# A change to a kernel

A Trainium2 kernel in raw Bass. Each change is traced through the code before it is run; then its result is given, and at the end why.

## The inputs

From the reference program:

~~~python
D_MODEL = 1024
BATCH = 1
SEQ = 512
DEPTH = 1
HEAD_DIM = 64
GRID_W = 64
NA_HEADS = 8
NA_WIN_ROWS = 8
NA_WIN_COLS = 16
NA_QCOL_BLOCK = 16
NA_KCOL_BLOCK = NA_QCOL_BLOCK + NA_WIN_COLS
DIL_CONFIGS = ((128, 1), (512, 4), (2048, 16))
DIL_HEADS_PER_GROUP = 4
DIL_N_GROUPS = len(DIL_CONFIGS)
DIL_QBLOCK = 64
ROT_DIM = HEAD_DIM // 4
ROPE_THETA = 500000.0
NA_WIDTH = NA_HEADS * HEAD_DIM
DIL_WIDTH = DIL_N_GROUPS * DIL_HEADS_PER_GROUP * HEAD_DIM
DIL_OUT_WIDTH = DIL_HEADS_PER_GROUP * HEAD_DIM
IN_WIDTH = 3 * NA_WIDTH + 3 * DIL_WIDTH + 2 * D_MODEL
PEER_HEADS = 8
PEER_NKEYS = 128
PEER_NEXPERTS = PEER_NKEYS * PEER_NKEYS
PEER_QDIM = 256
PEER_TOPK = 16
PEER_CHUNK = 256
PLE_DIM = 256
RMS_EPS = 1e-6
DEPTH_2 = 2
CHUNK = 64
N_EVEN = (DEPTH_2 + 1) // 2
N_ODD = DEPTH_2 // 2
DIFF_HEADS = 4
DIFF_HEAD_DIM = 64
DIFF_V_DIM = 2 * DIFF_HEAD_DIM
DIFF_WIDTH = DIFF_HEADS * DIFF_V_DIM
Q_BLOCK = 128
POOL_WINDOWS = (2, 4, 8, 16)
POOL_GROUPS = len(POOL_WINDOWS)
def setup_inputs(seed=0):
    out = dict(first_inputs(seed))
    for name, value in second_inputs(seed + 1).items():
        if name != "x":
            out[name + "_2"] = value
    return out
def setup_inputs(seed=0):
    import zlib
    import numpy as np
    out = dict(_drawn_inputs(seed))
    spreads = {}
    factors = {'qk_norm_dil': 2.931,
     'norm_ple': 3.419,
     'norm_final_2': 8.08,
     'ab_lambda_2': 3.387,
     'ab_subln_2': 5.201,
     'gla_b_gk_2': 3.288,
     'gla_norm_2': 27.522,
     'norm_ffn_2': 3.887}
    for name, (base, spread) in spreads.items():
        noise = np.random.default_rng([zlib.crc32(name.encode()), seed]).standard_normal(out[name].shape)
        drawn = base * np.exp(spread * noise) if base else spread * noise
        out[name] = jnp.asarray(drawn.astype(out[name].dtype))
    for name, factor in factors.items():
        out[name] = (out[name] * factor).astype(out[name].dtype)
    return out
~~~

## The kernel

This version passes the check below. Parts that the changes do not touch are left out, as marked.

~~~python
from contextlib import ExitStack
import concourse.bass as bass
from concourse import mybir
import numpy as np
F32 = mybir.dt.float32
F32R = mybir.dt.float32r
U32 = mybir.dt.uint32
I32 = mybir.dt.int32
ACT = mybir.ActivationFunctionType
ALU = mybir.AluOpType
AX = mybir.AxisListType
P = 128
T = 512
D = 1024
DC = D // P
TT = T // P
EPS = 1e-6
HD = 64
RING = 4
NEG = -1e30
GW, GR = 64, 8
NB_COLS, NB_WIN = 16, 32
NA_BLOCKS = GW // NB_COLS
# ... lines 24 to 30 left out
LAM_INIT = 0.8 - 0.6 * 1.0
CH = P
# ... lines 33 to 35 left out
GH = 4
# ... lines 37 to 45 left out
T_V = T_U + 128
T_PLE = T_V + 128
T_AB = T_PLE + 10
T_ABO = T_AB + 16
T_F0 = T_ABO + 8
T_GLA = T_F0 + 64
T_GLO = T_GLA + 24
# ... lines 53 to 61 left out
W_GLA = W_F0 + 32
W_F1 = W_GLA + 32
H_MIX = 8
# ... lines 65 to 71 stand in the diff
X_AB = X_PLE + DC
X_F0 = X_AB + 4 * DC
# ... lines 74 to 80 stand in the diff
C_SUBLN = 68
C_POOL = 69
C_BGK = 73
# ... lines 84 to 87 left out
M_ID, M_D, M_256, M_128, M_64, M_ROT = range(6)
WHOLE = [T_GATE + 3 * o + 2 for o in range(DC)] + [T_PLE, T_PLE + 5]
# ... lines 90 to 105 left out
def constants():
    f = np.float32
    mats = np.zeros((P, 6, P), f)
# ... lines 109 to 112 left out
    half = np.arange(P) // HD
# ... lines 114 to 152 left out
def program(nc, a, out, gates):
    with ExitStack() as ctx:
        sems = {}
        def S(name):
            if name not in sems:
                sems[name] = ctx.enter_context(nc.semaphore(name))
            return sems[name]
        def sb(name, shape, dt=F32):
            return ctx.enter_context(nc.sbuf_tensor("s_" + name, shape, dt))
# ... lines 162 to 165 left out
        xT = sb("xT", [P, DC, T])
        hS = sb("hS", [P, 2, DC, T], F32R)
        ring_at = nc.sbuf_base
        ring = sb("ring", [P, RING, DC, P])
        rhigh = sb("rhigh", [P, RING, DC, P], F32R)
        mats = sb("mats", [P, 6, P])
        small = sb("small", [P, C_END])
        sq = sb("sq", [P, 2, T])
# ... lines 174 to 179 stand in the diff
        pb = ctx.enter_context(nc.psum_tensor("pb", [P, 8, 512], F32))
        rlow = over(ring_at, 0, [P, RING, DC, P], F32R)
        def mat(n):
            return mats[:, n, :]
        def col(c):
            return small[:, c:c + 1]
        class Area:
            def __init__(self, at=0):
                self.at = at
            def take(self, *dims, dt=F32):
                size = int(np.prod(dims))
                if dt is F32R:
                    v = over(arena_at, self.at, [P, *dims], dt)
                    self.at += size
                    return v[tuple(slice(None) for _ in range(len(dims) + 1))]
                v = arena[:, self.at:self.at + size]
                self.at += size
                assert self.at <= ARENA, self.at
                if dt is not F32:
                    v = v.bitcast(dt)
                if len(dims) == 1:
                    return v
                names = "abcd"[:len(dims)]
                left = " ".join(names)
                return v.rearrange(f"p ({left}) -> p {left}", **dict(zip(names[1:], dims[1:])))
# ... lines 205 to 229 left out
        mS = Area(0).take(2, DC, T, dt=F32R)
        B = Area(2 * DC * T)
        sig = B.take(2, 2, T)
        mt = B.take(2, 2, T)
# ... lines 234 to 239 stand in the diff
        qh = C2.take(2, 2, T)
        ssb = C2.take(PH, 8, P)
        sbk = C2.take(8, P)
# ... lines 243 to 262 left out
        C.at = at_ch
        va_in = C.take(4, T)
# ... lines 265 to 271 stand in the diff
        dq = F.take(4, T)
        dk = F.take(4, T)
        dv = F.take(4, T)
# ... lines 275 to 287 left out
        G = Area()
        lq = G.take(GH, T)
        lk = G.take(GH, T)
        lv = G.take(TT, D)
        at_sg = G.at
        lg = G.take(DC, T)
# ... lines 294 to 305 left out
        gkl = G.take(T)
# ... lines 307 to 316 left out
        def _(sp):
# ... lines 318 to 322 left out
                    sp.wait_ge(S("tile_done"), n - RING + 1)
# ... lines 324 to 383 left out
            def out_tile(g, j, r):
                n = T_V + 16 * j + r
                sp.wait_ge(S("tile_done"), g * 16 + (n - RING + 1))
                src = a["ev"][bass.ds(g * 16 + (16 * j + r // 8 * 8), 8), :, r % 8, :]
                sp.dma_start(ring[:, n % RING, :, :], src.rearrange("k p o -> p k o"))\
                    .then_inc(S(f"w{n % RING}"), 16)
# ... lines 390 to 397 left out
            with sp.Fori(0, 7) as g:
                for r in range(16):
# ... lines 400 to 405 stand in the diff
                     .rearrange("k p o -> p k o"))
                if r < 4:
# ... lines 408 to 415 stand in the diff
            sp.dma_start(poolc, a["c_pool"].partition_broadcast(P)).then_inc(S("pool_in"), 16)
            sp.dma_start(poolw, a["poolw"]).then_inc(S("pool_in"), 16)
            sp.dma_start(diffm, a["c_diff"]).then_inc(S("diff_in"), 16)
            tiles(T_AB + 8, T_AB + 24, W_AB + 8)
# ... lines 420 to 423 left out
            ffn(0, T_F0)
            tiles(T_GLA, T_GLA + 8, W_GLA)
            sp.wait_ge(S("x_upd"), X_F0)
# ... lines 427 to 432 left out
            for c in range(DC):
                sp.wait_ge(S("final_done"), c + 1)
                sp.dma_start(out[:, c, :], xT[:, c, :]).then_inc(S("stored"), 16)
            sp.wait_ge(S("stored"), 16 * DC)
        @block.gpsimd
        def _(gp):
            def split(s, n, g=0, step=0):
                gp.wait_ge(S("w_high"), g * step + rounded(n))
                gp.tensor_tensor(rlow[:, s, :, :], ring[:, s, :, :], rhigh[:, s, :, :].bitcast(F32),
                                 ALU.subtract).then_inc(S("w_split"), 1)
            def splits(n0, n1):
                turns = (n1 - n0) // RING
                if turns > 1:
                    with gp.Fori(0, turns) as g:
                        for n in range(n0, n0 + RING):
                            split(n % RING, n, g, RING)
                    n0 += turns * RING
                for n in range(n0, n1):
                    split(n % RING, n)
            def keep(n):
                gp.wait_ge(S(f"w{n % RING}"), 16 * (n // RING + 1))
                gp.wait_ge(S("w_split"), n)
                gp.sem_inc(S("w_split"), 1)
            splits(0, T_GATE)
            for o in range(DC):
                splits(T_GATE + 3 * o, T_GATE + 3 * o + 2)
                keep(T_GATE + 3 * o + 2)
            splits(T_OUT, T_QUERY)
            splits(T_QUERY, T_PLE)
            for half in range(2):
                keep(T_PLE + 5 * half)
                splits(T_PLE + 5 * half + 1, T_PLE + 5 * half + 5)
            splits(T_AB, T_ABO)
# ... lines 466 to 473 stand in the diff
                    gp.tensor_copy(d2[:, 0:w], src[:, 0:w])
                    gp.tensor_tensor(d2[:, w:T], src[:, w:T], src[:, 0:T - w], ALU.add).then_inc(S("pool_a"), 1)
                    n += 1
                    gp.wait_ge(S("pool_a"), n)
                    src = d2
                gp.tensor_tensor(src, src, poolc[:, gi, :], ALU.mult).then_inc(S("pool_b"), 1)
                gp.wait_ge(S("pool_b"), gi + 1)
                gp.tensor_tensor(du[:, gi, :], src, du[:, gi, :], ALU.subtract).then_inc(S("pooled"), 1)
# ... lines 482 to 488 stand in the diff
            gp.wait_ge(S("lg_scaled"), 8)
            for c in range(NCH):
                gp.wait_ge(S("lo_copied"), c + 1)
                v = loT[:, :, c * CH:(c + 1) * CH]
                gp.tensor_tensor(v, v, lg[:, :, c * CH:(c + 1) * CH], ALU.mult).then_inc(S("lo_gated"), 1)
            splits(T_GLO + RING, T_END)
        @block.tensor
        def _(pe):
            mm = pe.matmul
            def three(dst, a_high, a_low, b_high, b_low, start, stop):
                mm(dst, a_high, b_high, start=start, stop=False)
                mm(dst, a_high, b_low, start=False, stop=False)
                return mm(dst, a_low, b_high, start=False, stop=stop)
            def slot(n):
# ... lines 503 to 510 stand in the diff
                mm(pb[:, MS_BANK[k], :], mat(M_D), sq[:, 1, :], start=False, stop=True).then_inc(S("sq_used"), 1)
            def norm_first():
                for c in range(DC):
# ... lines 514 to 519 stand in the diff
                    if hwait is not None:
                        pe.wait_ge(S("h_done"), hwait + c + 1)
                    m = three(pb[:, bank, :], rhigh[:, w, c, :], rlow[:, w, c, :], h[:, 0, c, :], h[:, 1, c, :],
                              c == 0, c == DC - 1)
                m.then_inc(S("tile_done"), 1)
            def by_token(dst, n, tokens, h=(hS[:, 0, :, :], hS[:, 1, :, :])):
                slot(n)
                slot(n + 1)
                s0 = n % RING
                dst = dst.rearrange("p (s o) -> p s o", o=P)
                for c in range(DC):
                    m = three(dst, h[0][:, c, tokens], h[1][:, c, tokens], rhigh[:, s0:s0 + 2, c, :],
                              rlow[:, s0:s0 + 2, c, :], c == 0, c == DC - 1)
                return m
            def tokens_of(t):
                return slice(t * P, (t + 1) * P)
            pe.wait_ge(S("consts"), 32)
            norm_first()
            for i in range(22):
                if i < 20:
                    if i >= 3:
                        pe.wait_ge(S("qk_normed"), max(i - 3, 1))
                    linear(T_QKNA + i, QK_BANK[i % 4], hwait=0 if i == 0 else None)
# ... lines 543 to 569 left out
                pe.sem_inc(S("tile_done"), 2)
# ... lines 571 to 634 left out
            def dil_out(s):
                u, h = divmod(s, 4)
                dst = pb[(h % 2) * HD:(h % 2 + 1) * HD, 6 + s % 2, 0:P]
# ... lines 638 to 657 left out
                m.then_inc(S("tile_done"), 1)
# ... lines 659 to 664 left out
            for i in range(PH + 1):
                if i < PH:
                    for half in range(2):
                        if i >= 2:
                            pe.wait_ge(S("q_copied"), 2 * (i - 2) + half + 1)
                        linear(T_QUERY + 2 * i + half, (0, 6)[i % 2] + half,
                               hwait=H_NORM[1] if i == 0 and half == 0 else None)
# ... lines 672 to 691 left out
                m.then_inc(S("tile_done"), 1)
# ... lines 693 to 701 left out
                m.then_inc(S("tile_done"), 1)
# ... lines 703 to 706 left out
            for n in range(3):
                for t in range(TT):
                    src = (choice[:, n, t, :] if n < 2 else
# ... lines 710 to 715 left out
            for t in range(T):
# ... lines 717 to 721 left out
                mm(pb[:, 4 + (t // 4) % 4, (t % 4) * P:(t % 4 + 1) * P], oh2[:, t // 8 % 2, t % 8, :],
# ... lines 723 to 726 left out
                up(T_U + k, k)
            pe.wait_ge(S("gb_copied"), T // 4)
# ... lines 729 to 774 stand in the diff
                i, h = divmod(s, 4)
                for e in range(2):
                    m = mm(pb[:, (s % 2) * 2 + e, 0:(i + 1) * P], dq[e * HD:(e + 1) * HD, h, i * P:(i + 1) * P],
                           dk[e * HD:(e + 1) * HD, h, 0:(i + 1) * P], start=True, stop=True)
# ... lines 779 to 796 left out
            def project(h):
                pe.wait_ge(S("pooled"), h + 1)
                mm(pb[:, POOL_BANK[h], :], poolw[:, h, :], du[:, h, :], start=True, stop=True).then_inc(S("pool_mm"), 1)
            def turn_block(i):
                pe.wait_ge(S("do_scaled"), i + 1)
                for h in range(4):
                    m = pe.transpose(pb[:, i, h * P:(h + 1) * P], dot[:, i, h * P:(h + 1) * P], mat(M_ID))
                m.then_inc(S("do_turned"), 1)
            def abo_half(o, chunks):
                w = slot(T_ABO + o)
                for c in chunks:
                    if o == 0 and c >= 4:
                        pe.wait_ge(S("h_done"), H_CAT + c - 3)
# ... lines 810 to 816 stand in the diff
            for i in range(3):
                turn_block(i)
# ... lines 819 to 824 left out
            pe.wait_ge(S("h_done"), H_CAT + 8)
            for o in range(DC):
                if o < 4:
                    abo_half(o, range(4)).then_inc(S("tile_done"), 1)
                else:
                    pe.wait_ge(S("x_upd"), X_PLE + o - 3)
                    linear(T_ABO + o, o)
            def ffn(k, layer, t0, x0):
                for i, (kind, j) in enumerate(ffn_tiles()):
                    if i == 3:
                        pe.wait_ge(S("std_done"), k + 1)
                    if i == 0:
                        linear(t0, 0, h=hF, hwait=H_NORM[k])
                        norm(k)
                    elif kind == "u":
                        up(t0 + i, 128 + 32 * layer + j, h=hF)
# ... lines 841 to 851 stand in the diff
                          c == 0, c == DC - 1)
            m.then_inc(S("gk_low"), 1)
            for n in range(4 * TT):
                if n >= 4:
                    pe.wait_ge(S("lv_copied"), n - 3)
                by_token(pb[:, 4 + (n + 1) % 4, 0:2 * P], T_GLA + 8 + 2 * (n // TT), tokens_of(n % TT))\
                    .then_inc(S("lv_done"), 1)
                if n == 0:
                    pe.wait_ge(S("gkl_copied"), 1)
                    pe.wait_ge(S("l_copied"), 8)
# ... lines 862 to 864 left out
                if n % TT == TT - 1:
                    pe.wait_ge(S("lv_done"), n + 1)
                    pe.sem_inc(S("tile_done"), 2)
# ... lines 868 to 934 left out
            def glo_half(o, half):
                w = slot(T_GLO + o)
                at = slice(half * 2 * CH, (half + 1) * 2 * CH)
                for c in range(DC):
                    if half == 0:
                        pe.wait_ge(S("h_done"), H_LO + 2)
                    elif c % 2 == 0:
                        pe.wait_ge(S("h_done"), H_LO + 5 + c // 2)
                    m = three(pb[:, o, at], rhigh[:, w, c, :], rlow[:, w, c, :], hS[:, 0, c, at], hS[:, 1, c, at],
                              c == 0, c == DC - 1)
                if half == 1:
                    m.then_inc(S("tile_done"), 1)
# ... lines 947 to 949 left out
            for o in range(DC):
                if o < 4:
                    glo_half(o, 1)
                else:
                    pe.wait_ge(S("x_upd"), X_F0 + o - 3)
                    linear(T_GLO + o, o % 4)
            ffn(6, 1, T_F1, X_GLA)
            norm(7)
        @block.scalar
# ... lines 959 to 965 stand in the diff
                for m in range(made[0], n + 1):
                    if m not in WHOLE:
                        part(m % RING, 16 * (m // RING + 1))
                made[0] = max(made[0], n + 1)
            def part(s, count):
                sc.wait_ge(S(f"w{s}"), count)
                sc.activation(rhigh[:, s, :, :], ring[:, s, :, :], ACT.Copy).then_inc(S("w_high"), 1)
            def square(k, c, x_before):
                sc.wait_ge(S("x_upd"), x_before - 7 + c)
                if c >= 3:
# ... lines 976 to 981 stand in the diff
            def highs(k):
                for c in range(DC):
                    high(H_NORM[k] + c, hS[:, 0, c, :], sq[:, c % 2, :])
            sc.wait_ge(S("x_in"), 16)
            sc.wait_ge(S("consts"), 32)
            for c in range(DC):
                if c >= 2:
                    sc.wait_ge(S("sq_used"), c - 1)
                sc.activation(sq[:, c % 2, :], xT[:, c, :], ACT.Square).then_inc(S("sq_done"), 1)
            sc.wait_ge(S("sq_used"), 8)
            sc.activation(std[:, 0, :], pb[:, MS_BANK[0], :], ACT.Sqrt, bias=eps).then_inc(S("std_done"), 1)
            parts(2)
            highs(0)
            for i in range(21):
                if i < 20:
                    parts(T_QKNA + i + 3)
                    sc.wait_ge(S("tile_done"), T_QKNA + i + 1)
# ... lines 999 to 1001 left out
                if i >= 1:
# ... lines 1003 to 1009 left out
                    sc.activation(std[:, j % 2, :], pb[:, 2 + j % 2, :], ACT.Sqrt,
                                  bias=col(C_EPS + 1) if query else eps,
                                  scale=64.0 if query else 1.0).then_inc(S("qk_std"), 1)
# ... lines 1013 to 1019 left out
            for n in range(5 * TT):
# ... lines 1021 to 1024 left out
                dst = (vd12[:, t, h:h + 2 * P] if n < 2 * TT else va[:, t, h:h + 2 * P] if n < 4 * TT
# ... lines 1026 to 1051 left out
            def dil_pt(s):
                src = pb[:, 4:6, :].rearrange("p b n -> p (b n)")[:, 0:768]
# ... lines 1054 to 1059 left out
                        sc.wait_ge(S("tile_done"), T_GATE + 3 * o + e + 1)
# ... lines 1061 to 1075 left out
                        sc.wait_ge(S("tile_done"), T_QUERY + 2 * i + half + 1)
# ... lines 1077 to 1089 left out
                sc.wait_ge(S("tile_done"), T_U + k + 1)
# ... lines 1091 to 1108 left out
            for q in range(T // 4):
# ... lines 1110 to 1114 left out
                src = pb[:, 4 + q % 4, :].rearrange("p (t i) -> p i t", i=P)
                sc.activation(gbuf[:, b % 2, :, t0:t0 + 4], src, ACT.Copy).then_inc(S("gb_copied"), 1)
# ... lines 1117 to 1124 left out
            with sc.Fori(0, 7) as g:
                for r in range(16):
                    if r % 8 == 0:
                        sc.wait_ge(S("tile_done"), g * 16 + (T_V + r))
                    act_high(8 + r, (r // 8 + 1) % 2, r % 8, g, 16)
                    m = T_V + r + 3
                    part(m % RING, g * 64 + 16 * (m // RING + 1))
            made[0] = T_V + 115
            for r in range(112, NK):
                if r < 120:
                    if r == 112:
                        sc.wait_ge(S("tile_done"), T_V + r)
# ... lines 1137 to 1157 stand in the diff
                    sc.wait_ge(S("e_act"), e - 1)
                    sc.activation(std[:, j % 2, :], ga[:, j % 2, :], ACT.Square).then_inc(S("e_raw"), 1)
                    if k >= 1:
                        act_high(e - 1, j // 8 % 2, k - 1)
# ... lines 1162 to 1194 stand in the diff
                    parts(T_AB + 15)
                if i >= 6 and i % 4 == 2:
                    parts(T_ABO + i // 4 - 1)
                if i >= 4 and i % 4 == 0:
                    j = i // 4 - 1
                    sc.wait_ge(S("tile_done"), T_AB + 12 + j + 1)
                    sc.activation(du[:, j, :], pb[:, 7, :], ACT.Copy).then_inc(S("d_copied"), 1)
# ... lines 1202 to 1212 left out
            def root(s0, s1):
                sc.wait_ge(S("do_sq"), s1)
                sc.activation(st3[:, s0:s1], st3[:, s0:s1], ACT.Sqrt, bias=col(C_EPS + 2),
                              scale=1.0 / (P * (1.0 - LAM_INIT) ** 2)).then_inc(S("do_std"), 1)
# ... lines 1217 to 1227 left out
            def high_pool(h):
                sc.wait_ge(S("pool_mm"), h + 1)
                sc.activation(hS[:, 0, 4 + h, :], pb[:, POOL_BANK[h], :], ACT.Identity, scale=col(C_POOL + h))\
                    .then_inc(S("h_high"), 1)
# ... lines 1232 to 1237 left out
            for i in range(4):
                sc.wait_ge(S("do_turned"), i + 1)
                sc.activation(hS[:, 0, 0:4, i * P:(i + 1) * P], pb[:, i, :].rearrange("p (h t) -> p h t", t=P),
                              ACT.Identity, scale=col(C_SUBLN)).then_inc(S("h_high"), 1)
            def ffn(k, layer, t0, x0, x_next):
                norm_plain(k, x0, t0)
# ... lines 1244 to 1258 stand in the diff
                    w = LEVELS[n]
                    buf = (lqs, lks)[side][:, (n + 1) % 2, :].rearrange("p (n two w) -> p n two w", two=2, w=w)
                    v = buf[:, :, 1 - side, :]
                    sc.activation(v, v, ACT.Exp).then_inc(S("lev_exp"), 1)
            parts(T_GLA + 11)
            sc.wait_ge(S("la_a"), 1)
            for h in range(GH):
                sc.activation(lz[:, h, :], pb[:, h, :], ACT.Abs, bias=col(C_BGK + h)).then_inc(S("lz_a"), 1)
            sc.wait_ge(S("lz_a"), 4)
            lzf = lz.rearrange("p h t -> p (h t)")
            sc.activation(lzf, lzf, ACT.Exp, scale=-1.0).then_inc(S("lz_a"), 1)
            sc.wait_ge(S("lz_a"), 5)
            sc.activation(lzf, lzf, ACT.Ln, bias=col(C_EPS + 3)).then_inc(S("lz_c"), 1)
            for n in range(4 * TT):
                if n % TT == 0:
# ... lines 1274 to 1280 stand in the diff
                    sc.activation(lks[:, 0, :], lks[:, 0, :], ACT.Exp).then_inc(S("lkd_exp"), 1)
                    sc.activation(ebl, lb.rearrange("p h (c w) -> p (h c) w", w=CH)[:, :, CH - 1], ACT.Exp)\
# ... lines 1283 to 1285 left out
            parts(T_GLA + 18)
            sc.wait_ge(S("lkt_turned"), 1)
            sc.activation(lkt.rearrange("p t h k -> p (t h k)"),
                          pb[:, 0:4, :].rearrange("p b n -> p (b n)"), ACT.Copy).then_inc(S("lkt_copied"), 1)
            for n in range(NL + 1):
                if n + 1 < NL:
                    level_exp(n + 1)
                sc.wait_ge(S("tile_done"), T_GLA + 16 + n + 1)
                sc.activation(lg[:, n, :], pb[:, 6 + n % 2, :], ACT.Copy).then_inc(S("lg_copied"), 1)
# ... lines 1295 to 1302 stand in the diff
            def high_piece(i):
                c, n0, n1 = pieces[i]
                at = slice(c * CH, (c + 1) * CH)
                high(H_LO + i, hS[:, 0, n0:n1, at], loT[:, n0:n1, at])
            for c in range(NCH):
                src = pb[:, c % 2 * 6:c % 2 * 6 + 2, :].rearrange("p b (v i) -> p (b v) i", i=CH)
# ... lines 1309 to 1311 left out
                sc.activation(lsq, src, ACT.Square).then_inc(S("lo_sq"), 1)
                sc.activation(loT[:, :, c * CH:(c + 1) * CH], src, ACT.Copy).then_inc(S("lo_copied"), 1)
# ... lines 1314 to 1316 left out
                sc.activation(rstd[:, c % 2, :], pb[:, 4 + c % 2, :], ACT.Sqrt, bias=eps).then_inc(S("lo_std"), 1)
# ... lines 1318 to 1324 left out
        def _(ve):
            def norm(k):
                ve.wait_ge(S("std_done"), k + 1)
                ve.reciprocal(rstd[:, 0, :], std[:, 0, :]).then_inc(S("rstd_done"), 1)
                ve.wait_ge(S("rstd_done"), k + 1)
                if k == 7:
                    for c in range(DC):
                        ve.scalar_tensor_tensor(xT[:, c, :], xT[:, c, :], col(C_GAIN + 8 * k + c), rstd[:, 0, :],
                                                ALU.mult, ALU.mult).then_inc(S("final_done"), 1)
                    return
                split(H_NORM[k],
# ... lines 1336 to 1341 stand in the diff
                    ve.wait_ge(S("sq_added"), 6 * (k - 1) + c - 1)
                ve.tensor_tensor(sq_sum, sq_sum, sq[:, c % 2, :], ALU.add).then_inc(S("sq_added"), 1)
            def split(h0, write, tmp, chunk, dst):
                for c in range(DC + 1):
                    if c < DC:
                        if c >= 2:
                            ve.wait_ge(S("h_done"), h0 + c - 1)
                        write(c, tmp[:, c % 2, :]).then_inc(S("h_raw"), 1)
                    if c >= 1:
                        ve.wait_ge(S("h_high"), h0 + c)
                        ve.tensor_tensor(dst[:, 1, chunk(c - 1), :], tmp[:, (c - 1) % 2, :],
                                         dst[:, 0, chunk(c - 1), :].bitcast(F32), ALU.subtract).then_inc(S("h_done"), 1)
            norm(0)
            ve.wait_ge(S("rope_in"), 16)
            for i in range(22):
                if i < 20:
                    ve.wait_ge(S("qk_std"), i + 1)
                    if i == 0:
                        ve.wait_ge(S("h_done"), 8)
                    ve.reciprocal(rstd[:, i % 2, :], std[:, i % 2, :]).then_inc(S("qk_rstd"), 1)
# ... lines 1362 to 1364 left out
                    raw, rs = pb[:, QK_BANK[i % 4], :], rstd[:, i % 2, :]
                    if i < 4:
                        raw, rs = (v.rearrange("p (r j w) -> p r j w", j=NA_BLOCKS, w=NB_COLS) for v in (raw, rs))
# ... lines 1368 to 1431 left out
            def na_outp(s):
# ... lines 1433 to 1435 left out
                dst = naT[:, c, :].rearrange("p (r w) -> p r w", w=GW)[:, :, j * NB_COLS:(j + 1) * NB_COLS]
# ... lines 1437 to 1459 left out
                ve.wait_ge(S("tile_done"), T_GATE + 3 * o + 3)
# ... lines 1461 to 1472 left out
                ve.wait_ge(S("tile_done"), T_OUT + o + 1)
# ... lines 1474 to 1584 left out
            def add_down(n, x, g=0, step=0):
                ve.wait_ge(S("tile_done"), g * step + (n + 1))
                ve.wait_ge(S("x_upd"), g * step + (x - 7))
# ... lines 1588 to 1599 left out
            for r in range(112, NK):
                if r + 9 < NK:
                    gated(9 + r)
                if r + 8 < NK:
                    act_low(8 + r, 1, r % 8)
# ... lines 1605 to 1622 stand in the diff
                                            1.0, 0.0, ALU.mult, ALU.add, lam[:, e:e + 1])
            m.then_inc(S("lam_dot"), 1)
            ve.wait_ge(S("lam_exp"), 1)
            ve.tensor_tensor(lam[:, 4:5], lam[:, 3:4], lam[:, 2:3], ALU.subtract).then_inc(S("lam_a"), 1)
# ... lines 1627 to 1632 stand in the diff
                    ve.wait_ge(S("diff_in"), 16)
                smax_of(DIFF0, s, [(dsc[:, s % 3, e, 0:w], pb[:, (s % 2) * 2 + e, 0:w], diffm[:, T - w:T])
                                    for e in range(2)], st2)
            def diff_prob(s):
                w = (s // 4 + 1) * P
                ve.reciprocal(st2[:, s % 2, 6:8], st2[:, s % 2, 4:6]).then_inc(S("at_rsum"), 1)
                ve.wait_ge(S("at_rsum"), DIFF0 + s + 1)
                v1, v2 = dsc[:, s % 3, 0, 0:w], dsc[:, s % 3, 1, 0:w]
                ve.tensor_scalar(st2[:, s % 2, 5:6], st2[:, s % 2, 7:8], lam[:, 5:6], None, ALU.mult)
                ve.tensor_scalar(v1, v1, st2[:, s % 2, 6:7], None, ALU.mult).then_inc(S("diff_both"), 1)
                ve.wait_ge(S("diff_both"), s + 1)
                return ve.scalar_tensor_tensor(v1, v2, st2[:, s % 2, 5:6], v1, ALU.mult, ALU.add)
            def diff_scale(i0, i1):
                r = st3[:, 4 * i0:4 * i1]
                ve.reciprocal(r, r).then_inc(S("do_rstd"), 1)
# ... lines 1648 to 1659 left out
            def low_pool(h):
                ve.wait_ge(S("h_high"), H_CAT + h + 1)
                ve.scalar_tensor_tensor(hS[:, 1, 4 + h, :], pb[:, POOL_BANK[h], :], col(C_POOL + h),
                                        hS[:, 0, 4 + h, :].bitcast(F32), ALU.mult, ALU.subtract).then_inc(S("h_done"), 1)
# ... lines 1664 to 1668 left out
            for i in range(4):
                at = slice(i * P, (i + 1) * P)
# ... lines 1671 to 1680 stand in the diff
                        sum_square(k, o - 1)
# ... lines 1682 to 1698 stand in the diff
                    ve.scalar_tensor_tensor(ga[:, j % 2, :], pb[:, j % 4, :], 0.0, rstd[:, 0, :],
                                            ALU.max, ALU.mult).then_inc(S("e_read"), 1)
                    if j % 8 >= 1:
                        act_low(e - 1, j // 8 % 2, j % 8 - 1)
# ... lines 1703 to 1716 stand in the diff
            m.then_inc(S("la_a"), 1)
            ve.wait_ge(S("la_a"), 1)
            ve.wait_ge(S("lz_c"), 1)
            laf = la.rearrange("p h t -> p (h t)")
            ve.tensor_tensor(laf, laf, lz.rearrange("p h t -> p (h t)"), ALU.subtract).then_inc(S("decay_step"), 1)
            ve.wait_ge(S("decay_step"), 1)
            ve.tensor_scalar(laf, laf, 1.0 / 16, None, ALU.mult).then_inc(S("decay_step"), 1)
# ... lines 1724 to 1736 left out
            ve.wait_ge(S("l_copied"), 8)
# ... lines 1738 to 1895 left out
~~~

## The check

Each version is built for the chip and then run in the instruction-level simulator with its race detector on. The run must end, and the outputs must be finite and agree with the reference within bounds. A version can fail by a data race, a semaphore race, a deadlock, NaN or inf, wrong values, a read of memory that it has not written, or a refusal by the build. The simulator fills memory that was never written with NaN and refuses most reads of bytes that still belong to an earlier tile.

## Change 1, to the kernel above

~~~diff
--- before.py
+++ after.py
@@ -65,7 +65,8 @@
 H_CAT = 40
 H_LO = 64
 H_NORM = [0, 16, 24, 32, 48, 56, 72, 80]
-H_PLAIN = H_NORM[4]
+def raw(n):
+    return n - DC * sum(h < n for h in (H_NORM[2], H_NORM[3], H_CAT, H_NORM[4], H_NORM[5], H_NORM[6]))
 X_MIX = 8
 X_PEER = X_MIX + 16 * DC
 X_PLE = X_PEER + DC
@@ -74,7 +75,7 @@
 X_GLA = X_F0 + DC
 X_F1 = X_GLA + 4 * DC
 QK_BANK = [0, 1, 6, 7]
-MS_BANK = [7, 7, 3, 7, 3, 3, 7, 3]
+MS_BANK = [7, 7, 7, 7, 3, 3, 7, 3]
 POOL_BANK = [7, 5, 3, 6]
 C_GAIN = 0
 C_QK = 64
@@ -174,6 +175,8 @@
         std = sb("std", [P, 2, T])
         rstd = sb("rstd", [P, 2, T])
         sq_sum = rstd[:, 1, :]
+        r_row = rstd[:, 0, :]
+        r_col = sb("r_col", [P, 8])
         ARENA = 28100
         arena_at = nc.sbuf_base
         arena = sb("arena", [P, ARENA])
@@ -234,6 +237,7 @@
         acts = nc.dram_tensor("acts", (NK, P, T), F32, kind="Internal").ap()
         actS = Area().take(2, 2, 8, T, dt=F32R)
         ga = Area(2 * 2 * 8 * T).take(2, T)
+        pT = Area(2 * 2 * 8 * T + 2 * T).take(2, T)
         C = Area()
         gbuf = C.take(2, P, GB)
         C2 = Area()
@@ -265,7 +269,6 @@
         gtile = C.take(4, T)
         hF = Area((ARENA - 2 * DC * T) // 8 * 8).take(2, DC, T, dt=F32R)
         E = Area()
-        pT = E.take(2, T)
         esig = E.take(2, T)
         et = E.take(2, T)
         F = Area()
@@ -400,6 +403,7 @@
                     out_tile(g, 0, r + 4)
                     sp.wait_ge(S("e_raw"), g * 16 + (r + 9))
                     act_in(r, g * 16 + (r + 12))
+            sp.dma_start(pT, a["pT"]).then_inc(S("p_in"), 16)
             for r in range(12):
                 n = T_V + 116 + r
                 tile(n, a["ev"][(116 + r) // 8 * 8:(116 + r) // 8 * 8 + 8, :, (116 + r) % 8, :]
@@ -408,8 +412,6 @@
                     sp.wait_ge(S("e_raw"), 121 + r)
                     act_in(r, 124 + r)
             tiles(T_PLE, T_PLE + RING, W_PLE)
-            sp.wait_ge(S("x_upd"), X_PEER)
-            sp.dma_start(pT, a["pT"]).then_inc(S("p_in"), 16)
             tiles(T_PLE + RING, T_PLE + 10, W_PLE + RING)
             tiles(T_AB, T_AB + 8, W_AB)
             sp.wait_ge(S("x_upd"), X_PLE)
@@ -466,8 +468,12 @@
             gp.wait_ge(S("pool_in"), 32)
             n = 0
             for gi in range(4):
-                gp.wait_ge(S("d_copied"), 16 + gi + 1)
+                gp.wait_ge(S("d_copied"), 8 + gi + 1)
                 src = du[:, gi, :]
+                gp.wait_ge(S("rstd_done"), 4)
+                gp.tensor_tensor(src, src, r_row, ALU.mult).then_inc(S("pool_a"), 1)
+                n += 1
+                gp.wait_ge(S("pool_a"), n)
                 for lvl in range(gi + 1):
                     w = 1 << lvl
                     d2 = ptmp[:, lvl % 2, :]
@@ -482,7 +488,12 @@
                 gp.wait_ge(S("pooled"), gi + 1)
                 splits(T_ABO + gi, T_ABO + gi + 1)
             splits(T_ABO + RING, T_F0)
-            splits(T_F0, T_GLO + RING)
+            splits(T_F0, T_GLA + 16 + RING)
+            gp.wait_ge(S("rstd_done"), 6)
+            for n in range(DC):
+                gp.wait_ge(S("lg_copied"), n + 1)
+                gp.tensor_tensor(lg[:, n, :], lg[:, n, :], r_row, ALU.mult).then_inc(S("lg_normed"), 1)
+                splits(T_GLA + 16 + RING + n, T_GLA + 16 + RING + n + 1)
             gp.wait_ge(S("lg_act"), 4)
             for n in range(DC):
                 gp.tensor_scalar(lg[:, n, :], lg[:, n, :], col(C_GLAN + n), None, ALU.mult).then_inc(S("lg_scaled"), 1)
@@ -503,8 +514,8 @@
                 pe.wait_ge(S("w_split"), n + 1)
                 return n % RING
             def norm(k):
-                if k == 3:
-                    pe.wait_ge(S("x_upd"), X_PLE)
+                if k in (2, 3):
+                    pe.wait_ge(S("x_upd"), (X_PEER, X_PLE)[k - 2])
                 pe.wait_ge(S("sq_added"), 6 * k)
                 mm(pb[:, MS_BANK[k], :], mat(M_D), sq_sum, start=True, stop=False)
                 pe.wait_ge(S("sq_done"), 8 * k + 8)
@@ -514,6 +525,12 @@
                     pe.wait_ge(S("sq_done"), c + 1)
                     mm(pb[:, MS_BANK[0], :], mat(M_D), sq[:, c % 2, :], start=c == 0, stop=c == DC - 1)\
                         .then_inc(S("sq_used"), 1)
+            def turn_root(k):
+                pe.wait_ge(S("rstd_done"), k + 1)
+                for t in range(TT):
+                    m = mm(pb[:, 6, t:t + 1], rstd[0:1, 0, t * P:(t + 1) * P], mats[0:1, M_ID, 0:1],
+                           start=t == 0, stop=t == TT - 1)
+                m.then_inc(S("r_turned"), 1)
             def linear(n, bank, h=hS, hwait=None):
                 w = slot(n)
                 for c in range(DC):
@@ -729,46 +746,53 @@
             with pe.Fori(0, 8) as g:
                 for r in range(16):
                     down(T_V + r, r // 8 * 8, X_MIX + r, r // 8, g, 16)
-            norm(2)
             pe.wait_ge(S("p_in"), 16)
             for half in range(2):
                 w = slot(T_PLE + 5 * half)
-                if half:
-                    pe.wait_ge(S("x_upd"), X_PEER + 4)
                 for o in range(4):
-                    if half == 0 and o == 3:
-                        pe.wait_ge(S("std_done"), 3)
+                    if half:
+                        pe.wait_ge(S("x_upd"), X_PEER + o + 1)
                     for c in range(2):
                         m = mm(pb[:, o, :], ring[:, w, o * 2 + c, :], pT[:, c, :], start=c == 0, stop=c == 1)
                 m.then_inc(S("tile_done"), 1)
+                if half == 0:
+                    norm(2)
                 for o in range(4):
                     if half == 1:
-                        pe.wait_ge(S("e_sig"), o + 1)
+                        pe.wait_ge(S("e_scaled"), o + 1)
+                    elif o == 3:
+                        pe.wait_ge(S("std_done"), 3)
                     linear(T_PLE + 5 * half + 1 + o, 4 + o, hwait=H_NORM[2] if half == 0 and o == 0 else None)
-            norm(3)
+            pe.wait_ge(S("x_upd"), X_PEER + 5)
             for i in range(8):
                 if i >= 4:
-                    pe.wait_ge(S("d_copied"), i - 3)
-                linear(T_AB + i, i % 4, hwait=H_NORM[3] if i == 0 else None)
+                    pe.wait_ge(S("qk_out"), i - 3)
+                linear(T_AB + i, i % 4, h=hF, hwait=H_NORM[3] if i == 0 else None)
+                if i == 0:
+                    norm(3)
+                if i == 4:
+                    turn_root(3)
+            pe.wait_ge(S("r_copied"), 1)
             for n in range(2 * TT):
                 if n >= 4:
-                    pe.wait_ge(S("d_copied"), 8 + n - 3)
-                by_token(pb[:, 4 + n % 4, 0:2 * P], T_AB + 8 + 2 * (n // TT), tokens_of(n % TT))\
-                    .then_inc(S("dv_done"), 1)
+                    pe.wait_ge(S("d_copied"), n - 3)
+                by_token(pb[:, 4 + n % 4, 0:2 * P], T_AB + 8 + 2 * (n // TT), tokens_of(n % TT),
+                         h=(hF[:, 0, :, :], hF[:, 1, :, :])).then_inc(S("dv_done"), 1)
                 if n % TT == TT - 1:
                     pe.wait_ge(S("dv_done"), n + 1)
                     pe.sem_inc(S("tile_done"), 2)
-            pe.wait_ge(S("d_copied"), 16)
+            pe.wait_ge(S("d_copied"), 8)
+            pe.wait_ge(S("qk_out"), 8)
             def pool_in(i):
                 j, r = divmod(i, 4)
                 n = T_AB + 12 + j
                 if r == 0:
                     slot(n)
                     if j >= 1:
-                        pe.wait_ge(S("d_copied"), 16 + j)
+                        pe.wait_ge(S("d_copied"), 8 + j)
                 for c in range(2 * r, 2 * r + 2):
-                    m = three(pb[:, 7, :], rhigh[:, n % RING, c, :], rlow[:, n % RING, c, :], hS[:, 0, c, :],
-                              hS[:, 1, c, :], c == 0, c == DC - 1)
+                    m = three(pb[:, 7, :], rhigh[:, n % RING, c, :], rlow[:, n % RING, c, :], hF[:, 0, c, :],
+                              hF[:, 1, c, :], c == 0, c == DC - 1)
                 if r == 3:
                     m.then_inc(S("tile_done"), 1)
             def diff_scores(s):
@@ -810,7 +834,7 @@
                     m = three(pb[:, 4 + o, :], rhigh[:, w, c, :], rlow[:, w, c, :], hS[:, 0, c, :], hS[:, 1, c, :],
                               c == 4, c == 3)
                 return m
-            pe.wait_ge(S("d_copied"), 20)
+            pe.wait_ge(S("d_copied"), 12)
             pe.wait_ge(S("at_max"), DIFF0 + 16)
             for h in range(3):
                 project(h)
@@ -841,11 +865,17 @@
                     else:
                         down(t0 + i, 128 + 32 * layer + j // 8 * 8, x0 + j, j // 8 % 2)
             ffn(4, 0, T_F0, X_AB)
-            norm(5)
             for i in range(8):
+                if i == 3:
+                    pe.wait_ge(S("std_done"), 6)
                 if i >= 4:
                     pe.wait_ge(S("l_copied"), i - 3)
                 linear(T_GLA + i, i % 4, hwait=H_NORM[5] if i == 0 else None)
+                if i == 0:
+                    norm(5)
+                if i == 4:
+                    turn_root(5)
+            pe.wait_ge(S("r_copied"), 2)
             pe.wait_ge(S("gkw_split"), 2)
             for c in range(DC):
                 m = three(pb[0:16, 4, :], gkwh[:, c, :], gkwl[:, c, :], hS[:, 0, c, :], hS[:, 1, c, :],
@@ -959,7 +989,7 @@
         def _(sc):
             eps = col(C_EPS)
             def high(n, dst, src):
-                sc.wait_ge(S("h_raw"), n + 1 - DC * ((n > H_CAT) + (n > H_PLAIN)))
+                sc.wait_ge(S("h_raw"), raw(n) + 1)
                 sc.activation(dst, src, ACT.Copy).then_inc(S("h_high"), 1)
             made = [0]
             def parts(n):
@@ -976,6 +1006,17 @@
                     sc.wait_ge(S("sq_added"), 6 * (k - 1) + c - 2)
                 sc.activation(sq_sum if c == 0 else sq[:, c % 2, :], xT[:, c, :], ACT.Square)\
                     .then_inc(S("sq_done"), 1)
+            def plain(k, c, x_before, dst):
+                sc.wait_ge(S("x_upd"), x_before - 7 + c)
+                sc.activation(dst[:, 0, c, :], xT[:, c, :], ACT.Identity, scale=col(C_GAIN + 8 * k + c))\
+                    .then_inc(S("h_high"), 1)
+                square(k, c, x_before)
+            def column(k):
+                sc.wait_ge(S("r_turned"), k)
+                if k == 2:
+                    sc.wait_ge(S("d_copied"), 8)
+                sc.activation(r_col[:, 0:TT], pb[:, 6, 0:TT], ACT.Copy).then_inc(S("r_copied"), 1)
+                sc.wait_ge(S("r_copied"), k)
             def mean_root(k):
                 sc.wait_ge(S("sq_used"), 8 + k)
                 sc.activation(std[:, 0, :], pb[:, MS_BANK[k], :], ACT.Sqrt, bias=eps).then_inc(S("std_done"), 1)
@@ -1137,21 +1178,21 @@
                     act_high(8 + r, 1, r % 8)
                 parts(T_V + r + 3)
                 if r >= 120:
-                    square(2, r - 120, X_PEER)
+                    plain(2, r - 120, X_PEER, hS)
             def norm_plain(k, x0, t0):
                 for c in range(DC):
                     parts(t0 - 5 + c)
-                    sc.wait_ge(S("x_upd"), x0 - 7 + c)
-                    sc.activation(hF[:, 0, c, :], xT[:, c, :], ACT.Identity, scale=col(C_GAIN + 8 * k + c))\
-                        .then_inc(S("h_high"), 1)
-                    square(k, c, x0)
+                    plain(k, c, x0, hF)
                 mean_root(k)
             def hidden(t0, e0, k_next, x_next):
                 for i, (kind, j) in enumerate(ffn_tiles()):
                     parts(min(t0 + i + 3, T_END - 1))
                     if kind == "v":
                         if j >= 24:
-                            square(k_next, j - 24, x_next)
+                            if k_next == 5:
+                                plain(5, j - 24, x_next, hS)
+                            else:
+                                square(k_next, j - 24, x_next)
                         continue
                     e, k = e0 + j, j % 8
                     sc.wait_ge(S("e_read"), e + 1)
@@ -1162,33 +1203,25 @@
                     if k == 7:
                         act_high(e, j // 8 % 2, k)
             mean_root(2)
-            highs(2)
             for o in range(DC):
                 parts(T_PLE + 4 + o + (o >= 4))
-                sc.wait_ge(S("tile_done"), T_PLE + 2 + o + (o >= 4))
-                if o >= 2:
-                    sc.wait_ge(S("x_upd"), X_PEER + o - 1)
-                sc.activation(esig[:, o % 2, :], pb[:, 4 + o % 4, :], ACT.Sigmoid).then_inc(S("e_sig"), 1)
+                sc.wait_ge(S("e_scaled"), o + 1)
+                sc.activation(esig[:, o % 2, :], esig[:, o % 2, :], ACT.Sigmoid).then_inc(S("e_sig"), 1)
                 if o >= 1:
-                    square(3, o - 1, X_PLE)
-            square(3, 7, X_PLE)
+                    plain(3, o - 1, X_PLE, hF)
+            plain(3, 7, X_PLE, hF)
             mean_root(3)
-            parts(T_AB + 2)
-            highs(3)
             sc.wait_ge(S("lam_dot"), 1)
             sc.activation(lam[:, 2:4], lam[:, 0:2], ACT.Exp).then_inc(S("lam_exp"), 1)
-            for i in range(8):
-                parts(T_AB + i + 3)
-                sc.wait_ge(S("tile_done"), T_AB + i + 1)
-                dst = dq[:, i, :] if i < 4 else dk[:, i - 4, :]
-                sc.activation(dst, pb[:, i % 4, :], ACT.Copy, scale=0.125 if i < 4 else 1.0)\
-                    .then_inc(S("d_copied"), 1)
+            parts(T_AB + 10)
+            column(1)
             for n in range(2 * TT):
                 if n % TT == 0:
                     parts(T_AB + 8 + 2 * (n // TT) + 3)
                 sc.wait_ge(S("dv_done"), n + 1)
                 h = n // TT * 2 * P
-                sc.activation(dv[:, n % TT, h:h + 2 * P], pb[:, 4 + n % 4, 0:2 * P], ACT.Copy)\
+                sc.activation(dv[:, n % TT, h:h + 2 * P], pb[:, 4 + n % 4, 0:2 * P], ACT.Identity,
+                              scale=r_col[:, n % TT:n % TT + 1])\
                     .then_inc(S("d_copied"), 1)
             def pool_in(i):
                 if i == 2:
@@ -1244,15 +1277,8 @@
                 hidden(t0, 128 + 32 * layer, k + 1, x_next)
             ffn(4, 0, T_F0, X_AB, X_F0)
             mean_root(5)
-            highs(5)
-            for i in range(8):
-                parts(T_GLA + i + 3)
-                sc.wait_ge(S("tile_done"), T_GLA + i + 1)
-                dst2 = lq[:, i, :] if i < 4 else lk[:, i - 4, :]
-                sc.activation(dst2, pb[:, i % 4, :], ACT.Copy, scale=float(P ** -0.5) if i < 4 else 1.0)\
-                    .then_inc(S("l_copied"), 1)
-            sc.wait_ge(S("gk_low"), 1)
-            sc.activation(gkl[0:16, :], pb[0:16, 4, :], ACT.Copy).then_inc(S("gkl_copied"), 1)
+            parts(T_GLA + 10)
+            column(2)
             def level_exp(n):
                 for side in range(2):
                     sc.wait_ge(S("lev_sub"), 2 * n + side + 1)
@@ -1274,7 +1300,8 @@
                     parts(T_GLA + 8 + 2 * (n // TT) + 3)
                 sc.wait_ge(S("lv_done"), n + 1)
                 h = n // TT * 2 * P
-                sc.activation(lv[:, n % TT, h:h + 2 * P], pb[:, 4 + (n + 1) % 4, 0:2 * P], ACT.Copy)\
+                sc.activation(lv[:, n % TT, h:h + 2 * P], pb[:, 4 + (n + 1) % 4, 0:2 * P], ACT.Identity,
+                              scale=r_col[:, n % TT:n % TT + 1])\
                     .then_inc(S("lv_copied"), 1)
                 if n == 9:
                     sc.wait_ge(S("decay_step"), 4)
@@ -1295,8 +1322,8 @@
                 parts(T_GLA + 16 + n + 3)
             sc.wait_ge(S("lev_mm"), NL - 1)
             sc.activation(lqs[:, 0, :], lb.rearrange("p h t -> p (h t)"), ACT.Exp).then_inc(S("lqe_exp"), 1)
-            sc.wait_ge(S("lg_copied"), 8)
             for n in range(0, DC, 2):
+                sc.wait_ge(S("lg_normed"), n + 2)
                 v = lg[:, n:n + 2, :]
                 sc.activation(v, v, ACT.Silu).then_inc(S("lg_act"), 1)
             parts(T_GLO + 3)
@@ -1336,6 +1363,14 @@
                       lambda c, to: ve.scalar_tensor_tensor(to, xT[:, c, :], col(C_GAIN + 8 * k + c),
                                                             rstd[:, 0, :], ALU.mult, ALU.mult),
                       sq, lambda c: c, hS)
+            def low_plain(k, c, dst):
+                ve.wait_ge(S("h_high"), H_NORM[k] + c + 1)
+                ve.scalar_tensor_tensor(dst[:, 1, c, :], xT[:, c, :], col(C_GAIN + 8 * k + c),
+                                        dst[:, 0, c, :].bitcast(F32), ALU.mult, ALU.subtract).then_inc(S("h_done"), 1)
+            def invert_root(k):
+                ve.wait_ge(S("std_done"), k + 1)
+                ve.reciprocal(r_row, std[:, 0, :]).then_inc(S("rstd_done"), 1)
+                ve.wait_ge(S("rstd_done"), k + 1)
             def sum_square(k, c):
                 ve.wait_ge(S("sq_done"), 8 * k + c + 1)
                 if c >= 2:
@@ -1605,18 +1640,24 @@
                 if r >= 122:
                     sum_square(2, r - 121)
                 add_down(T_V + r, X_MIX + r)
-            ve.wait_ge(S("x_upd"), X_PEER)
-            norm(2)
+                if r >= 121:
+                    low_plain(2, r - 121, hS)
+            low_plain(2, 7, hS)
+            invert_root(2)
             for o in range(DC):
                 if o >= 2:
                     sum_square(3, o - 1)
+                ve.wait_ge(S("tile_done"), T_PLE + 2 + o + (o >= 4))
+                ve.tensor_tensor(esig[:, o % 2, :], pb[:, 4 + o % 4, :], r_row, ALU.mult).then_inc(S("e_scaled"), 1)
                 ve.wait_ge(S("e_sig"), o + 1)
                 ve.tensor_tensor(et[:, o % 2, :], pb[:, o % 4, :], esig[:, o % 2, :], ALU.mult)\
                     .then_inc(S("e_mul"), 1)
                 ve.wait_ge(S("e_mul"), o + 1)
                 ve.tensor_tensor(xT[:, o, :], xT[:, o, :], et[:, o % 2, :], ALU.add).then_inc(S("x_upd"), 1)
-            ve.wait_ge(S("x_upd"), X_PLE)
-            norm(3)
+                if o >= 1:
+                    low_plain(3, o - 1, hF)
+            low_plain(3, 7, hF)
+            invert_root(3)
             for e in range(2):
                 l0 = C_LAM + 2 * e * HD
                 m = ve.tensor_tensor_reduce(lamp[:, e, :], small[:, l0:l0 + HD], small[:, l0 + HD:l0 + 2 * HD],
@@ -1627,6 +1668,11 @@
             ve.wait_ge(S("lam_a"), 1)
             ve.tensor_scalar(lam[:, 5:6], lam[:, 4:5], -LAM_INIT, None, ALU.add).then_inc(S("lam_a"), 1)
             ve.wait_ge(S("lam_a"), 2)
+            for i in range(8):
+                dst3 = dq[:, i, :] if i < 4 else dk[:, i - 4, :]
+                ve.wait_ge(S("tile_done"), T_AB + i + 1)
+                ve.scalar_tensor_tensor(dst3, pb[:, i % 4, :], 0.125 if i < 4 else 1.0, r_row, ALU.mult, ALU.mult)\
+                    .then_inc(S("qk_out"), 1)
             def diff_max(s):
                 w = (s // 4 + 1) * P
                 if s == 0:
@@ -1671,10 +1717,6 @@
                 ve.wait_ge(S("h_high"), H_CAT + 4 + i + 1)
                 ve.scalar_tensor_tensor(hS[:, 1, 0:4, at], pb[:, i, :].rearrange("p (h t) -> p h t", t=P), col(C_SUBLN),
                                         hS[:, 0, 0:4, at].bitcast(F32), ALU.mult, ALU.subtract).then_inc(S("h_done"), 1)
-            def low_plain(k, c):
-                ve.wait_ge(S("h_high"), H_NORM[k] + c + 1)
-                ve.scalar_tensor_tensor(hF[:, 1, c, :], xT[:, c, :], col(C_GAIN + 8 * k + c),
-                                        hF[:, 0, c, :].bitcast(F32), ALU.mult, ALU.subtract).then_inc(S("h_done"), 1)
             def ffn(k, layer, t0, x0, bank0):
                 for o in range(DC):
                     if o >= 2:
@@ -1682,17 +1724,17 @@
                     ve.wait_ge(S("tile_done"), t0 - DC + o + 1)
                     add_x(o, bank0 + o % 4)
                     if o >= 1:
-                        low_plain(k, o - 1)
-                low_plain(k, DC - 1)
-                ve.wait_ge(S("std_done"), k + 1)
-                ve.reciprocal(rstd[:, 0, :], std[:, 0, :]).then_inc(S("rstd_done"), 1)
-                ve.wait_ge(S("rstd_done"), k + 1)
+                        low_plain(k, o - 1, hF)
+                low_plain(k, DC - 1, hF)
+                invert_root(k)
                 for i, (kind, j) in enumerate(ffn_tiles()):
                     e = 128 + 32 * layer + j
                     if kind == "v":
                         if j >= 26:
                             sum_square(k + 1, j - 25)
                         add_down(t0 + i, x0 + j)
+                        if k == 4 and j >= 25:
+                            low_plain(5, j - 25, hS)
                         continue
                     ve.wait_ge(S("tile_done"), t0 + i + 1)
                     ve.wait_ge(S("e_raw"), e - 1)
@@ -1703,14 +1745,21 @@
                     if j % 8 == 7:
                         act_low(e, j // 8 % 2, 7)
             ffn(4, 0, T_F0, X_AB, 4)
-            ve.wait_ge(S("x_upd"), X_F0)
-            norm(5)
+            low_plain(5, 7, hS)
+            invert_root(5)
             ve.wait_ge(S("gk_in"), 48)
             ve.tensor_copy(gkwh, gkw).then_inc(S("gkw_split"), 1)
             ve.wait_ge(S("gkw_split"), 1)
             ve.tensor_tensor(gkwl, gkw, gkwh.bitcast(F32), ALU.subtract).then_inc(S("gkw_split"), 1)
             ve.memset(latt, 0.0)
             ve.memset(lks[:, 1, :], 0.0)
+            for i in range(8):
+                dst2 = lq[:, i, :] if i < 4 else lk[:, i - 4, :]
+                ve.wait_ge(S("tile_done"), T_GLA + i + 1)
+                ve.scalar_tensor_tensor(dst2, pb[:, i % 4, :], float(P ** -0.5) if i < 4 else 1.0, r_row,
+                                        ALU.mult, ALU.mult).then_inc(S("l_copied"), 1)
+            ve.wait_ge(S("gk_low"), 1)
+            ve.tensor_tensor(gkl[0:16, :], pb[0:16, 4, :], rstd[0:16, 0, :], ALU.mult).then_inc(S("gkl_copied"), 1)
             ve.wait_ge(S("gk_done"), 1)
             for h in range(GH):
                 m = ve.tensor_scalar(la[:, h, :], pb[:, h, :], col(C_BGK + h), 0.0, ALU.add, ALU.min)
~~~

### Trace

1. The hunks, in order.
   - `raw(n)` replaces `H_PLAIN`. `MS_BANK[2]` goes from 3 to 7.
   - `r_row` names `rstd[:, 0, :]`, and `r_col` is a new `[P, 8]` tensor.
   - `pT` moves to arena 17408..18432, so `esig` and `et` shift to 0 and 1024.
   - SP loads `pT` earlier, without the `x_upd` wait.
   - GpSimd multiplies `du` and `lg` by `r_row`, adds `lg_normed`, and rearranges its splits.
   - TensorE reorders `norm(2)`, `norm(3)` and `norm(5)`, adds `turn_root` (bank 6, `r_turned`), waits on `e_scaled`, `qk_out` and `r_copied`, and reads `hF` for the AB tiles.
   - ScalarE gets `plain` and `column`. `highs(2)`, `highs(3)` and `highs(5)` go, as do its q/k copies. The PLE sigmoid now reads `esig` after `e_scaled`.
   - VectorE gets `low_plain(k, c, dst)`, `invert_root`, the `e_scaled` multiply, and the scaled q/k and `gkl` evacuations.

2. `raw`. Increments of `h_raw` now come from norm 0, the mix split and norm 1 (24 in all), then from the LO pieces. `raw(64)` counts 24, 32, 40, 48 and 56 as below 64, giving 64 - 40 = 24, so the first LO piece waits for 25. `raw(16..23)` subtracts nothing. The counts agree.

3. Space and overlap. `ga` ends at 16384 + 1024 = 17408, and `pT` ends at 18432. `hF` starts at (28100 - 8192)//8*8 = 19904 and ends at 28096, so these three are disjoint. Whether `va_in` or `gtile`, placed at `at_ch`, touches `pT` depends on omitted lines, as does the end of area F below `hF`.

4. Tail of the peer phase, `r` = 120..127. ScalarE at r=120 runs `plain(2, 0, X_PEER, hS)`, waiting for `x_upd` X_PEER - 7, which is VectorE's add at r=120. VectorE at r=121 adds and then `low_plain(2, 0, hS)` waits `h_high` 25, which `plain(2, 0)` gives. At r=122, `sum_square(2, 1)` needs `sq_done` 18, from ScalarE's r=121, whose `x_upd` came from VectorE's r=121. At r=127, `sum_square(2, 6)` needs `sq_done` 23, from ScalarE's r=126. Each printed wait here looks back one trip, so no circle arises from them.

5. Does `norm(2)` on bank 7 collide? It waits `x_upd` X_PEER, and `linear` into bank 7 at o=3 waits `std_done` 3, which follows the Sqrt read of that bank. The bank used by `down` is not printed. The half 0 projections go to banks 0..3 before `norm(2)`.

6. PLE loop, ScalarE side. Trip `o` is: `parts(...)`, `sc.wait_ge(S("e_scaled"), o + 1)`, Sigmoid with `e_sig`, then for o >= 1 `plain(3, o - 1, X_PLE, hF)`, whose `square` gives `sq_done`. The removed code waited only on `tile_done` and `x_upd` X_PEER + o - 1, both satisfiable without VectorE reaching trip `o`.

7. PLE loop, VectorE side. Trip `o` is: for o >= 2 `sum_square(3, o - 1)`, then the `tile_done` wait, then the multiply giving `e_scaled` o + 1, then the `e_sig` wait, the product and the add. `sum_square(k, c)` opens with `ve.wait_ge(S("sq_done"), 8 * k + c + 1)`.

8. Can trip 2 proceed? The values by hand:
   - `sq_done` is 24 after norms 0, 1 and 2.
   - o=0: VectorE gives `e_scaled` 1. ScalarE gives `e_sig` 1 and has no `plain`. VectorE raises `x_upd` to X_PEER + 1.
   - o=1: VectorE gives `e_scaled` 2. ScalarE gives `e_sig` 2, then runs `plain(3, 0)`, which waits X_PLE - 7 = X_PEER + 1, already met. `h_high` becomes 33 and `sq_done` 25. VectorE finishes its add and `low_plain(3, 0, hF)`, whose wait of 33 is met.
   - o=2: VectorE begins with `sum_square(3, 1)`, waiting for `sq_done` 3*8 + 1 + 1 = 26. That increment is in `plain(3, 1)`, which ScalarE runs in its trip 2 only after `e_scaled` 3. `e_scaled` 3 is given by VectorE after this very `sum_square`.

9. Is there another source for either count? `e_scaled` is incremented only by that VectorE multiply. The printed `sq_done` increments are the norm 0 Square and `square`, each giving eight per norm. If a surplus existed, the matching waits `8 * k + c + 1` and `8 * k + 8` in the passing code would no longer order their reads, so 25 is the value. The Trainium skill describes ScalarE and VectorE queues as strict FIFO, so neither engine can pass its blocked wait. Nothing closes this circle.

10. The ffn loop uses a similar pattern, `sum_square(k, ...)` ahead of `add_x`. There ScalarE's `norm_plain` waits `x_upd` x0 - 7 + c, and no sigmoid handshake stands in front of `plain`. So the circle is special to the PLE loop.

11. Remaining places, briefly.
    - `turn_root(3)` writes bank 6 after `rstd_done` 4, which follows VectorE's last PLE read. `r_copied` 1 precedes `by_token` into bank 6.
    - `start=t == 0` clears the bits once, and the later columns overwrite.
    - `column(2)` awaits its own copy before `r_col` is used as a scale.
    - `d_copied` now totals 8 + 4 = 12, matching TensorE's wait.
    - GpSimd's last interleaved split, T_GLO+3, comes after `lg_normed` 8, so ScalarE's Silu loop can end and reach `parts(T_GLO + 3)`.
    - ScalarE writes `rstd[:, 0, :]` in the LO part only after those `lg_normed` waits.

12. Weighing. The circle of step 8 lies on every schedule, since it is made of program order on two in-order engines and two semaphores with one source each. The hidden overlaps of step 3 remain open, but no printed line shows a fault there. The forecast is that the run stops in the PLE loop at o=2: VectorE waits for `sq_done` 26, ScalarE for `e_scaled` 3, and TensorE, SP and GpSimd stall behind them.

Verdict before the run: it deadlocks (chance of passing: 3 in 100).

### Result

The version deadlocked.

~~~text
DeadlockException: Deadlock detected!
simulate(): machine quiescent with 40 timeline(s) still parked — deadlock:
  core 0 I-10084: parked on SemWait { wait: SyncWait { sync_type: semaphore, id: 114, ant_name: Some("x_upd"), wait_mode: sem_ge_imm, wait_value: Some(139), wait_reg: None }, receive_overhead_ns: 29 }
  core 0 I-1232: parked on SemWait { wait: SyncWait { sync_type: semaphore, id: 108, ant_name: Some("tile_done"), wait_mode: sem_ge_imm, wait_value: Some(340), wait_reg: None }, receive_overhead_ns: 0 }
  core 0 I-1781: parked on SemWait { wait: SyncWait { sync_type: semaphore, id: 140, ant_name: Some("w_high"), wait_mode: sem_ge_imm, wait_value: Some(332), wait_reg: None }, receive_overhead_ns: 35 }
  core 0 I-17889: parked on SemWait { wait: SyncWait { sync_type: semaphore, id: 184, ant_name: Some("e_scaled"), wait_mode: sem_ge_imm, wait_value: Some(3), wait_reg: None }, receive_overhead_ns: 8 }
[cut]
~~~

## Trying a fix

Step 8 found this fault. ScalarE is parked on `e_scaled` 3; `x_upd` 139 is X_PEER + 3, TensorE's projection at o=2. The cut message hides VectorE's line. A repair must put the multiply before `sum_square(3, o - 1)`; moving that call below the add suffices.

~~~diff
--- before.py
+++ after.py
@@ -1646,6 +1646,4 @@
             invert_root(2)
             for o in range(DC):
-                if o >= 2:
-                    sum_square(3, o - 1)
                 ve.wait_ge(S("tile_done"), T_PLE + 2 + o + (o >= 4))
                 ve.tensor_tensor(esig[:, o % 2, :], pb[:, 4 + o % 4, :], r_row, ALU.mult).then_inc(S("e_scaled"), 1)
@@ -1655,4 +1653,6 @@
                 ve.wait_ge(S("e_mul"), o + 1)
                 ve.tensor_tensor(xT[:, o, :], xT[:, o, :], et[:, o % 2, :], ALU.add).then_inc(S("x_upd"), 1)
+                if o >= 2:
+                    sum_square(3, o - 1)
                 if o >= 1:
                     low_plain(3, o - 1, hF)
~~~

In trip o, `e_scaled` o + 1 now precedes the wait for `sq_done` 24 + o, so `plain(3, o - 1)` can run. Its own wait for `sq_added` 12 + o - 3 looks back to trip o - 2. The six sums still reach 18 before `norm(3)`. The remaining risk is a fault the deadlock hid: the left-out placements around `pT` and `hF`, or the reordered norm 3 and norm 5. The printed waits there agree, so passing is likely. Chance of passing: 80 in 100.

The patched version passed the check.

The run confirms the reordered trip on the simulator; the patched version was not run on a chip. The patch cures the fault and keeps the whole change. The sum now follows the add instead of opening the trip. "A repair must put the multiply before" is false: on ScalarE, `plain(3, o - 1, X_PLE, hF)` could instead stand before the `e_scaled` wait. Attributing `x_upd` to TensorE is an inference.

## Why change 1 failed

The deciding rule, from the code, is that an engine may not wait for an increment whose producer first needs an increment that this engine gives only after that wait. Before the change, ScalarE's sigmoid waited for TensorE's tile and an earlier add, so it never needed VectorE to get past the `sum_square` of the same trip. The skill pages describe both engines' queues as strict FIFO, so a chip would hang as well (not run).

The trace in hindsight. The forecast was right. Step 8 decided it, with steps 6 and 7 supplying the program order and step 9 ruling out another source for either count.

One sentence is too wide: step 4 says that each printed wait looks back one trip, but ScalarE's `x_upd` wait in `plain(2, r - 120, X_PEER, hS)` needs VectorE's add of the same trip. VectorE's own `h_high` and `sq_done` waits do look back one trip, so the step's conclusion stands.

Step 3 left the overlap of `pT` with `va_in` or `gtile`, and the end of area F, to left-out lines, and step 5 did the same for the bank of `down`. The patched version keeps those allocations and that `down` call, so the check found no fault there. Step 10's contrast with the ffn loop holds: there `plain` for chunk 1 needs only the add of VectorE's trip 1.

To carry over. When an evacuation is split so that a second engine waits on a new semaphore within each trip, list each engine's waits and increments in program order for the first trip with every branch active. Check that no wait ahead of the new increment needs work that the other engine does only after its own wait for that increment.
